# A change to a kernel

A Trainium2 kernel in Tile. Each change is traced through the code before it is run; then its result is given, and at the end why.

## The inputs

From the reference program:

~~~python
D_MODEL = 1024
BATCH = 1
SEQ = 2048
DEPTH = 1
N_Q_HEADS = 8
N_KV_HEADS = 2
HEAD_DIM = 64
WINDOW = 128
ATTN_BLOCK = WINDOW
ROPE_THETA = 10000.0
MLSTM_HEADS = 4
MLSTM_HEAD_DIM = 128
MLSTM_CHUNK = 64
CONV_WIDTH = 4
D_FF = -(-8 * D_MODEL // (3 * 256)) * 256
NORM_EPS = 1e-6
ATTN_Q_WIDTH = N_Q_HEADS * HEAD_DIM
ATTN_KV_WIDTH = N_KV_HEADS * HEAD_DIM
MLSTM_WIDTH = MLSTM_HEADS * MLSTM_HEAD_DIM
IN_SPLIT_SIZES = (ATTN_Q_WIDTH, ATTN_KV_WIDTH, ATTN_KV_WIDTH,
                  MLSTM_WIDTH, MLSTM_WIDTH, MLSTM_WIDTH, MLSTM_WIDTH,
                  MLSTM_HEADS, MLSTM_HEADS, D_MODEL, D_MODEL)
IN_WIDTH = sum(IN_SPLIT_SIZES)
kernel_name = 'hybrid_swa_sink_mlstm_gated_block'
~~~

The reference program's inputs, by name, type and shape:

~~~text
x: float32 [1, 2048, 1024]
c: float32 [1, 1024]
positions: int32 [1, 2048]
w_ada: float32 [1, 1024, 6144]
b_ada: float32 [1, 6144]
g_pre_mix: float32 [1, 1024]
g_post_mix: float32 [1, 1024]
w_in: float32 [1, 1024, 4872]
b_if: float32 [1, 8]
conv_w: float32 [1, 4, 1024]
conv_b: float32 [1, 1024]
attn_sinks: float32 [1, 8]
mlstm_norm_w: float32 [1, 512]
w_branch_attn: float32 [1, 512, 1024]
w_branch_mlstm: float32 [1, 512, 1024]
w_out: float32 [1, 1024, 1024]
g_pre_ffn: float32 [1, 1024]
g_post_ffn: float32 [1, 1024]
w_ffn_gate: float32 [1, 1024, 2816]
w_ffn_up: float32 [1, 1024, 2816]
w_ffn_down: float32 [1, 2816, 1024]
~~~

## The kernel

This version passes the check below. Parts that the changes do not touch are left out, as marked.

~~~python
import math
from contextlib import ExitStack
import numpy as np
import concourse.bass as bass
import concourse.tile as tile
from concourse import mybir
from concourse.masks import make_identity
F32 = mybir.dt.float32
F32R = mybir.dt.float32r
I32 = mybir.dt.int32
U32 = mybir.dt.uint32
AF = mybir.ActivationFunctionType
# ... lines 13 to 15 left out
P = 128
S = 2048
D = 1024
KD = D // P
TB = 512
NT = TB // P
NBLK = S // TB
FF = 2816
NFF = FF // P
T2 = 1024
# ... lines 26 to 28 left out
MH, MD = 4, 128
# ... lines 30 to 40 left out
PI = math.pi
def _parts(value, bits):
    out, rest = [], value
    for b in bits:
        if b is None:
            out.append(float(np.float32(rest)))
            break
        e = math.floor(math.log2(abs(rest))) if rest else 0
        q = 2.0 ** (e - b + 1)
        part = math.floor(rest / q) * q
        out.append(part)
        rest -= part
    return out
def decoder_block(ctx: ExitStack, tc: tile.TileContext, a: dict, out: bass.AP, dbg=None):
    nc = tc.nc
    V, A, G, T = nc.vector, nc.scalar, nc.gpsimd, nc.tensor
    x_d = a["x"][0]
    w_in = a["w_in"][0]
    p1, p1k = ExitStack(), ExitStack()
    const = ctx.enter_context(tc.tile_pool(name="const", bufs=1))
    const.tile([P, 8], F32, name="const_end")
    small = ctx.enter_context(tc.tile_pool(name="small", bufs=2))
    small.tile([P, 8], F32, name="small_end", bufs=1)
    wpool = ctx.enter_context(tc.tile_pool(name="wpool", bufs=2))
    hpool = ctx.enter_context(tc.tile_pool(name="hpool", bufs=1))
# ... lines 66 to 73 stand in the diff
    def nm(s):
        uid[0] += 1
        return f"{s}{uid[0]}"
    def acc_tile():
        return ps_acc.tile([P, 512], F32, tag="acc", name=nm("acc"))
    def mix_tile():
        return ps_mix.tile([P, 512], F32, tag="mix", name=nm("mix"))
    def tx(shape, dtype=F32):
        return tpool.tile(shape, dtype, tag="tx", name=nm("tx"), bufs=6)
    def tm(shape, dtype=F32):
        return mpool.tile(shape, dtype, tag="tm", name=nm("tm"), bufs=9)
    def big(shape, dtype=F32):
        t = bpool.tile([P, 2048], dtype, tag="big", name=nm("big"))
        return t.rearrange("p (k c) -> p k c", k=shape[0])
    w_ada = a["w_ada"][0]
    def load_x(src, big, i):
        xb = big([2, D])
        nc.sync.dma_start(xb, src[i * 256:(i + 1) * 256, :].rearrange("(t p) c -> p t c", p=P))
        return xb
    def load_ada(c0, n):
        kn = 2048 // n
        raws = {0: [], 1: []}
        for k0 in range(0, KD, 4):
            for part in (0, 1):
                if k0 % kn == 0:
                    raws[part].append(big([kn, n]))
# ... lines 100 to 102 left out
    x_first = [load_x(x_d, big, 0)]
# ... lines 104 to 116 left out
    x_first.append(load_x(x_d, big, 1))
# ... lines 118 to 125 left out
    ada_raws = {c0: load_ada(c0, n) for c0, n, _ in ADA[:ADA_AHEAD[0]]}
# ... lines 127 to 137 left out
    V.tensor_scalar(cneg, mt_prev, NEG, None, op0=ALU.mult)
# ... lines 139 to 160 left out
    now = [0.0]
    streams = []
    def mm(o, lhsT, rhs, start, stop, resumed=False):
        n = int(np.prod(rhs.shape[1:]))
        now[0] += max(110.0, n * 0.422) if rhs.dtype == F32R else max(218.0, n * 1.7)
        T.matmul(o, lhsT=lhsT, rhs=rhs, start=start, stop=stop, skip_group_check=resumed)
    def transpose(o, i):
        now[0] += 110.0
# ... lines 169 to 186 stand in the diff
    def finish(sts):
        for st in sts:
            while not st[2]:
                now[0] = max(now[0], min(q[0] for q in streams))
                tick()
    RAWC = KD * 264
    def raw_tile(shape):
        n = int(np.prod(shape))
        t = wpool.tile([P, RAWC], F32, tag="raw", name=nm("raw"))
        return t[:, :n].rearrange("p (k c) -> p k c", k=shape[0])
    def split_tile(name):
        return wpool.tile([P, 1024], F32R, tag="split", name=nm(name), bufs=4)
    def split(src, shape, pair_heads=False, eng=V):
# ... lines 200 to 203 left out
        if pair_heads:
            for k in range(shape[0]):
# ... lines 206 to 208 left out
                eng.tensor_tensor(lk, sv, hk.bitcast(F32), op=ALU.subtract)
        else:
            A.copy(hv, src)
            eng.tensor_tensor(lv, src, hv.bitcast(F32), op=ALU.subtract)
        return hv, lv
    class Raw:
        def __init__(self, load):
            self.load, self.tile, self.left = load, None, 0
    class Piece:
        def __init__(self, raw, view, shape, mms, pair_heads=False):
# ... lines 219 to 221 left out
    def mm3(ps, l, r, first, last):
        mm(ps, l[0], r[0], first, False)
        mm(ps, l[0], r[1], False, False)
        mm(ps, l[1], r[0], False, last)
    def raw_cols(w, nk, c0, n):
        def load():
            t = raw_tile([nk, n])
            nc.sync.dma_start(t, w[:, c0:c0 + n].rearrange("(k p) c -> p k c", p=P))
            return t
        return Raw(load)
    def raw_rows(w, k0, nk, c0):
        def load():
            t = raw_tile([nk, 512])
            nc.sync.dma_start(t, w[k0 * P:(k0 + nk) * P, c0:c0 + 512].rearrange("(k p) c -> p k c", p=P))
            return t
        return Raw(load)
# ... lines 238 to 250 left out
    def token_group(srcs, nk, n, lhs, evac, pair_heads=False, stagger=1):
# ... lines 252 to 254 left out
        def make(si, k0, kc):
            def mms(wt):
                if not acc:
                    acc.extend(acc_tile() for _ in range(NT))
                held.append((wt, k0, kc))
                if len(srcs) - stagger <= si < len(srcs) - 1:
                    return
                for t in range(NT):
                    for w_, k0_, kc_ in held:
                        for j in range(kc_):
                            kk = k0_ + j
                            mm3(acc[t][:, :n], lhs(kk, t), (w_[0][:, j, :], w_[1][:, j, :]), kk == 0, kk == nk - 1)
# ... lines 267 to 271 left out
        for si, (raw, view, k0, kc) in enumerate(srcs):
            yield Piece(raw, view, [kc, n], make(si, k0, kc), pair_heads)
    def srcs_rows(w, nk, c0):
        for k0 in range(0, nk, 4):
            kn = min(4, nk - k0)
# ... lines 277 to 279 left out
    def run(items, between):
        items = list(items)
        pieces = [p for p in items if isinstance(p, Piece)]
        raws = []
        for p in pieces:
            if p.raw not in raws:
                raws.append(p.raw)
        nload = nsplit = 0
        done = 0
        def advance():
            nonlocal nload, nsplit
            while True:
                alive = sum(1 for r in raws[max(0, nload - 3):nload] if r.left)
                if nload < len(raws) and alive < 2:
                    between.get(nload, lambda: None)()
                    raws[nload].tile = raws[nload].load()
                    nload += 1
                    continue
                if nsplit < len(pieces) and nsplit < done + 2 and pieces[nsplit].raw.tile is not None:
# ... lines 299 to 305 left out
        for it in items:
            if not isinstance(it, Piece):
                it()
                continue
            for _ in it.mms(it.wt):
                tick()
            tick()
# ... lines 313 to 320 left out
    gg_m = mpool.tile([P, D], F32, name="gg_m")
    gg_f_d = tc.dram_tile([P, D], F32, name="gg_f_d")
    def ada_tail(acc, part, ch, kind):
        c0 = part * D + ch * 256
        ps = mix_tile()
        if kind in ("scale", "shift"):
            for j in range(2):
                mm(ps[:, j:j + 1], acc[:, j * P:(j + 1) * P], ones[:, 0:1], True, True)
            for j in range(2):
                t = ch * 2 + j
                if kind == "scale":
                    dst, g = (s1, "g_pre_mix") if part == 1 else (s2, "g_pre_ffn")
                    V.scalar_tensor_tensor(dst[:, t:t + 1], ps[:, j:j + 1], b1[:, part * 8 + t:part * 8 + t + 1],
                                           col(g, t), op0=ALU.add, op1=ALU.mult)
                else:
                    dst = sh1 if part == 0 else sh2
                    V.tensor_tensor(dst[:, t:t + 1], ps[:, j:j + 1], col("b_ada", part * 8 + t), op=ALU.add)
        else:
            g = "g_post_mix" if part == 2 else "g_post_ffn"
            gb = tx([P, 256])
            nc.sync.dma_start(gb, a[g][:, ch * 256:(ch + 1) * 256].to_broadcast([P, 256]))
            mm(ps[:, :256], ones, acc, True, True)
            if part == 2:
                V.tensor_tensor(gg_m[:, ch * 256:(ch + 1) * 256], ps[:, :256], gb, op=ALU.mult)
# ... lines 345 to 354 left out
    def ada_first(c0, n, raws, on_pe):
        t0, nt = c0 // P, n // P
        acc = [tm([P, n]) for _ in range(2)]
        pt = mix_tile()
# ... lines 359 to 367 left out
        for part in (0, 1):
            r = 1 if part in on_pe else P
            for j in range(nt):
                mm(pt[:, part * 8 + j:part * 8 + j + 1], acc[part][:r, j * P:(j + 1) * P], ones[:r, 0:1], True, True)
        V.tensor_tensor(sh1[:, t0:t0 + nt], pt[:, :nt], col("b_ada", t0, nt), op=ALU.add)
        V.tensor_tensor(s1[:, t0:t0 + nt], pt[:, 8:8 + nt], b1[:, 8 + t0:8 + t0 + nt], op=ALU.add)
        V.tensor_tensor(s1[:, t0:t0 + nt], s1[:, t0:t0 + nt], col("g_pre_mix", t0, nt), op=ALU.mult)
    def ada_stream(parts, gap):
        for part, kind in parts:
            for ch in range(4):
                c0 = part * D + ch * 256
                acc = small.tile([P, 256], F32, tag="acc_ada", name=nm("acc_ada"), bufs=1)
                for k0 in range(0, KD, 2):
                    raw = tx([P, 2, 256])
                    nc.sync.dma_start(raw, w_ada[:, c0:c0 + 256].rearrange("(p k) c -> p k c", k=KD)[:, k0:k0 + 2, :])
                    ada_terms(acc, raw, k0, 2)
                    yield gap
                if kind == "gate":
                    br = tx([1, 256])
                    nc.sync.dma_start(br, a["b_ada"][:, c0:c0 + 256])
                    V.tensor_tensor(acc[0:1, :], acc[0:1, :], br, op=ALU.add)
                    yield gap
                ada_tail(acc, part, ch, kind)
                yield gap
    def rsqrt_of_sumsq(ss, n, r=None):
        ms = small.tile([P, 4], F32, tag="ms", name=nm("ms"), bufs=4)
        V.tensor_scalar(ms[:, :n], ss, 1.0 / D, EPS, op0=ALU.mult, op1=ALU.add)
        if r is None:
            r = small.tile([P, 4], F32, tag="rs", name=nm("rs"), bufs=6)
# ... lines 397 to 399 left out
    def hprep(key, src, big, s_c, sh_c, first=False):
# ... lines 401 to 404 left out
        xbs = x_first if first else [load_x(src, big, i) for i in range(2)]
        for i in range(2):
            xb = xbs[i]
            ss = small.tile([P, 4], F32, tag="ss", name=nm("ss"), bufs=4)
            for t in range(2):
                for hf in range(2):
                    junk = tx([P, 512])
                    A.activation(junk, xb[:, t, hf * 512:(hf + 1) * 512], AF.Square, accum_out=ss[:, 2 * hf + t:2 * hf + t + 1])
            V.tensor_tensor(ss[:, 0:2], ss[:, 0:2], ss[:, 2:4], op=ALU.add)
            r = rsqrt_of_sumsq(ss[:, 0:2], 2)
            for t in range(2):
# ... lines 416 to 419 left out
                xs.append(xb[:, t, :])
        yield L_X
        for k in range(KD):
            ps = mix_tile()
            for t in range(NT):
                transpose(ps[:, t * P:(t + 1) * P], xs[t][:, k * P:(k + 1) * P])
            A.activation(hi[:, k, :], ps, AF.Identity, scale=s_c[:, k:k + 1], bias=sh_c[:, k:k + 1])
            v = tx([P, 512])
            A.activation(v, ps, AF.Identity, scale=s_c[:, k:k + 1], bias=sh_c[:, k:k + 1])
# ... lines 429 to 435 stand in the diff
                st["ss"] = small.tile([P, 8], F32, tag="ss8", name=nm("ss8"), bufs=2)
                st["keep"] = keep([NT, 512])
# ... lines 438 to 447 stand in the diff
            sx = small.tile([P, 2], F32, tag="sx", name=nm("sx"), bufs=4)
# ... lines 449 to 454 stand in the diff
                else:
# ... lines 456 to 461 stand in the diff
        for hf in range(2):
# ... lines 463 to 469 stand in the diff
    x1 = [tc.dram_tile([TB, D], F32, name=f"x1_{b}") for b in range(NBLK)]
    def rope_tables(b):
        def t_():
            return tx([P, NT, 32])
        y, t1, t2, fr = t_(), t_(), t_(), t_()
        V.tensor_tensor(y, inv_freq.unsqueeze(1).to_broadcast([P, NT, 32]),
                        pos[:, b * NT:(b + 1) * NT].unsqueeze(2).to_broadcast([P, NT, 32]), op=ALU.mult)
        MAG = 1.5 * 2.0 ** 23
        def rnd(dst, src, step, scale=None):
            if scale is None:
                V.tensor_scalar(dst, src, MAG * step, None, op0=ALU.add)
            else:
                V.tensor_scalar(dst, src, scale, MAG * step, op0=ALU.mult, op1=ALU.add)
            V.tensor_scalar(dst, dst, -MAG * step, None, op0=ALU.add)
        first = True
        for e in (20, 8):
            rnd(t1, y, 2.0 ** e)
            V.tensor_tensor(y, y, t1, op=ALU.subtract)
# ... lines 488 to 493 left out
            rnd(t2, t1, 1.0, scale=fa * sc)
            V.scalar_tensor_tensor(t2, t1, fa * sc, t2, op0=ALU.mult, op1=ALU.subtract)
            if first:
                V.tensor_copy(fr, t2)
            else:
                V.tensor_tensor(fr, fr, t2, op=ALU.add)
            V.scalar_tensor_tensor(fr, t1, fb * sc, fr, op0=ALU.mult, op1=ALU.add)
            V.scalar_tensor_tensor(fr, t1, fc * sc, fr, op0=ALU.mult, op1=ALU.add)
            first = False
        rnd(t1, fr, 1.0)
        V.tensor_tensor(fr, fr, t1, op=ALU.subtract)
        p1, p2, p3 = _parts(2.0 * PI, (12, 12, None))
        def reduce_(z):
            rnd(t1, z, 1.0, scale=1.0 / (2.0 * PI))
            for p_ in (p1, p2, p3):
                V.scalar_tensor_tensor(z, t1, -p_, z, op0=ALU.mult, op1=ALU.add)
# ... lines 510 to 514 left out
        V.scalar_tensor_tensor(t2, y, -1.0, y, op0=ALU.mult, op1=ALU.min)
        sin = small.tile([P, NT, 32], F32, tag="sin", name=nm("sin"), bufs=1)
        cos = small.tile([P, NT, 32], F32, tag="cos", name=nm("cos"), bufs=1)
        A.activation(sin, y, AF.Sin)
        A.activation(cos, t2, AF.Sin, bias=half_pi[:, 0:1])
# ... lines 520 to 522 left out
    vat = kvp.tile([P, NT + 1, P], F32, name="vat")
    vmt = kvp.tile([P, NT, MH, MD + 1], F32, name="vmt")
    for t in range(NT):
# ... lines 526 to 528 left out
    gt = kvp.tile([P, NT, 36], F32, name="gt")
# ... lines 530 to 536 left out
    def c_tile(n):
        C[n] = kvp.tile([P, MH, MD + 1], F32, tag="cst", name=nm("cst"), bufs=3)
        return C[n]
    hp0 = hprep(0, x_d[0:TB, :], big, s1, sh1, first=True)
    next(hp0)
    tables = {}
    def first_h(c0, n, on_pe):
        ada_first(c0, n, ada_raws[c0], on_pe)
        for _ in range(n // P):
            next(hp0)
    w_ba = a["w_branch_attn"][0]
    w_bm = a["w_branch_mlstm"][0]
    def block(b):
        R = {}
        def lhs_h(kk, t):
            return tuple(p_[:, kk, t * P:(t + 1) * P] for p_ in H[b])
        def rhs_h(kk):
            return tuple(p_[:, kk, :] for p_ in H[b])
        def big_of(key, dtype=F32):
            if key not in R:
                R[key] = big([4, TB], dtype)
            return R[key]
        def rope(ps, heads, t):
# ... lines 560 to 573 left out
            V.tensor_tensor(yy[:, :, 0, :], yy[:, :, 0, :], zz[:, :, 0, :], op=ALU.subtract)
            (G if heads == HKV else V).tensor_tensor(yy[:, :, 1, :], yy[:, :, 1, :], zz[:, :, 1, :], op=ALU.add)
            return y
        def q_stream(t, y):
            yield L_ROPE
            qth, qtl = big_of("qth", F32R), big_of("qtl", F32R)
            pt = mix_tile()
            for j in range(GQ):
                transpose(pt[:, j * P:(j + 1) * P], y[:, j * P:(j + 1) * P])
            pv = pt.rearrange("p (j t) -> p j t", j=GQ)
            hi = qth[:, :, t * P:(t + 1) * P]
            A.activation(hi, pv, AF.Copy, scale=HD ** -0.5)
            V.scalar_tensor_tensor(qtl[:, :, t * P:(t + 1) * P], pv, HD ** -0.5, hi.bitcast(F32), op0=ALU.mult, op1=ALU.subtract)
        R["qk"] = []
        def evac_q(t, ps):
            R["qk"].append(spawn(q_stream(t, rope(ps, HQ, t))))
        yield from token_group(srcs_rows(w_in, KD, C_Q), KD, 512, lhs_h, evac_q, pair_heads=True)
        def carry():
            if b > 0:
                V.tensor_copy(kth[:, :P], kth[:, TB:TB + P].bitcast(F32))
                V.tensor_copy(ktl[:, :P], ktl[:, TB:TB + P].bitcast(F32))
                V.tensor_copy(vat[:, 0, :], vat[:, NT, :])
        yield carry
        def load_kv():
            raw = raw_tile([KD, 264])
            nc.sync.dma_start(raw[:, :, :256], w_in[:, C_K:C_K + 256].rearrange("(k p) c -> p k c", p=P))
            nc.sync.dma_start(raw[:, :, 256:], w_in[:, C_IF:C_IF + 8].rearrange("(k p) c -> p k c", p=P))
            return raw
        def k_stream(t, y):
            yield L_ROPEK
            pt = mix_tile()
            transpose(pt[:, :P], y)
            hi = kth[:, (t + 1) * P:(t + 2) * P]
            A.copy(hi, pt[:, :P])
            V.tensor_tensor(ktl[:, (t + 1) * P:(t + 2) * P], pt[:, :P], hi.bitcast(F32), op=ALU.subtract)
        def evac_kv(t, ps):
# ... lines 610 to 612 left out
            R["qk"].append(spawn(k_stream(t, rope(ps, HKV, t))))
        raw_kv = Raw(load_kv)
        yield from token_group([(raw_kv, (lambda r, j=j: r[:, j:j + 2, :]), j, 2) for j in range(0, KD, 2)], KD, 264, lhs_h, evac_kv)
        def gates():
            fv = gt[:, :, 32:36]
            e_, u_, d_, l_, n_ = [small.tile([P, NT, 4], F32, tag=f"sp{i}", name=nm("sp"), bufs=1) for i in range(5)]
# ... lines 619 to 623 left out
            V.tensor_tensor(d_, e_, d_, op=ALU.subtract)
            V.reciprocal(n_, u_)
            V.tensor_tensor(d_, d_, n_, op=ALU.mult)
            V.tensor_tensor(l_, l_, d_, op=ALU.add)
            V.scalar_tensor_tensor(fv, fv, 0.0, l_, op0=ALU.min, op1=ALU.subtract)
            yield L_GATE
            pg = mix_tile()
            for t in range(NT):
# ... lines 632 to 637 left out
            for t in range(NT):
# ... lines 639 to 643 left out
            V.tensor_tensor(rw[0:4, :], ig, bc_, op=ALU.subtract)
            V.tensor_tensor(rw[32:36, :], bc_, mrow[:, 1:], op=ALU.subtract)
            V.tensor_scalar(rw[64:68, :], mrow[:, 1:], -1.0, None, op0=ALU.mult)
            sm = small.tile([MH, 8], F32, tag="sm", name=nm("sm"), bufs=1)
# ... lines 648 to 653 left out
            mp = small.tile([P, MH, 8], F32, tag="mp", name=nm("mp"), bufs=1)
# ... lines 655 to 657 left out
            for t in range(NT):
                transpose(pc_[:, t * 68:(t + 1) * 68], rw[:, t * P:(t + 1) * P])
            cl = small.tile([P, NT, 3, 4], F32, tag="cl", name=nm("cl"), bufs=1)
            pv_ = pc_[:, :NT * 68].rearrange("p (t w) -> p t w", t=NT)
            for i in range(3):
                V.tensor_copy(cl[:, :, i, :], pv_[:, :, 32 * i:32 * i + 4])
            ex = small.tile([P, 3, NT, MH], F32, tag="ex", name=nm("ex"), bufs=1)
# ... lines 665 to 670 left out
        def attention(t):
# ... lines 672 to 681 left out
            banks = {}
            sc = {g: tm([P, GQ, P]) for g in range(2)}
            for jj in range(2):
                for g in range(2):
                    banks[g, jj] = mix_tile()
                for u in range(2):
                    j = 2 * jj + u
                    for lt, rt, st_, sp_ in ((qth, kth, True, False), (qth, ktl, False, False), (qtl, kth, False, True)):
                        for g in range(2):
                            pr = slice(g * 64, (g + 1) * 64)
                            mm(banks[g, jj][:, u * 256 + k0:u * 256 + 256], lt[pr, j, qs], rt[pr, ks], st_, sp_)
                for g in range(2):
                    bv = banks[g, jj].rearrange("p (u k) -> p u k", u=2)
                    dst = sc[g][:, 2 * jj:2 * jj + 2, :]
                    A.copy(dst, bv[:, :, P:])
                    mk = m_prev.bitcast(U32).unsqueeze(1).to_broadcast([P, 2, P])
                    V.copy_predicated(dst, mk, negc.unsqueeze(1).to_broadcast([P, 2, P]) if first else bv[:, :, :P])
# ... lines 699 to 705 left out
            V.tensor_tensor(es, sinks, mx, op=ALU.subtract)
# ... lines 707 to 717 left out
            for g in range(2):
                pt = mix_tile()
                for j in range(GQ):
                    transpose(pt[:, j * P:(j + 1) * P], sc[g][:, j, :])
                pc = tm([P, GQ, P])
                ptv = pt.rearrange("p (j q) -> p j q", j=GQ)
                V.tensor_tensor(pc, ptv, mt_cur.unsqueeze(1).to_broadcast([P, GQ, P]), op=ALU.mult)
                pcs.append(pc)
                if not first:
                    pp = tm([P, GQ, P])
                    V.tensor_tensor(pp, ptv, mt_prev.unsqueeze(1).to_broadcast([P, GQ, P]), op=ALU.mult)
                    pps.append(pp)
                yield L_PT if g == 0 else L_PV
            yps = mix_tile()
            for src_, tt, st_, sp_ in ((pcs, t + 1, True, first), (pps, t, False, True)):
                for g, p_ in enumerate(src_):
                    mm(yps[g * 64:(g + 1) * 64, :], vat[:, tt, g * 64:(g + 1) * 64], p_.rearrange("p j q -> p (j q)"), st_, sp_)
            now[0] -= 1500.0
            yv = yps.rearrange("p (j q) -> p j q", j=GQ)
            A.copy(yah[:, :, qs], yv)
            V.tensor_tensor(yal[:, :, qs], yv, yah[:, :, qs].bitcast(F32), op=ALU.subtract)
# ... lines 739 to 742 left out
        def stage2():
            finish(R["qk"])
            R["att"] = [spawn(attention_pair((0, 2)), L_QK), spawn(attention_pair((1, 3)), L_QK + L_ATT2)]
            R["gs"] = [spawn(gates(), L_QK)]
            if b == 0:
                R["ada_m"] = [spawn(ada_stream([(2, "gate")], 5000.0))]
# ... lines 749 to 755 left out
        def evac_qk(i, ps):
# ... lines 757 to 766 left out
            dst = big_of("qm" if i < 4 else "km")[:, i % 4, :]
# ... lines 768 to 775 left out
        def chunk_state(c):
# ... lines 777 to 779 left out
            n_ = b * NT + c
            Cnew = c_tile(n_ + 1)
# ... lines 782 to 793 left out
            if n_ > 0:
# ... lines 795 to 800 left out
            pcn = [mix_tile() for _ in range(2)]
            for hh in range(MH):
                mm(pcn[hh // 2][:, (hh % 2) * 129:(hh % 2) * 129 + 129], kw[:, hh, :], vmt[:, c, hh, :], True, True)
            for hh in range(MH):
                o = pcn[hh // 2][:, (hh % 2) * 129:(hh % 2) * 129 + 129]
                if n_ == 0:
                    V.tensor_copy(Cnew[:, hh, :], o)
                else:
                    V.scalar_tensor_tensor(Cnew[:, hh, :], C[n_][:, hh, :], ex[:, 2, c, hh:hh + 1], o, op0=ALU.mult, op1=ALU.add)
        def chunk_out(c):
# ... lines 811 to 814 left out
            n_ = b * NT + c
# ... lines 816 to 822 left out
            st = small.tile([P, MH, 6], F32, tag="st", name=nm("st"))
            mv = small.tile([P, MH, 2], F32, tag="mv", name=nm("mv"))
            vr = small.tile([P, MH], F32, tag="vr", name=nm("vr"))
            pn = [mix_tile() for _ in range(2)]
            for hh in range(MH):
                o = pn[hh // 2][:, (hh % 2) * 129:(hh % 2) * 129 + 129]
                if n_ > 0:
                    mm(o, qs_[:, hh, :], C[n_][:, hh, :], True, False)
                mm(o, wd[:, hh, :], vmt[:, c, hh, :], n_ == 0, True)
            for hh in range(MH):
                V.bn_stats(st[:, hh, :], pn[hh // 2][:, (hh % 2) * 129:(hh % 2) * 129 + P])
            for h2 in range(2):
                V.tensor_copy(den[:, 2 * h2:2 * h2 + 2], pn[h2][:, :258].rearrange("p (u w) -> p u w", u=2)[:, :, P])
            for hh in range(MH):
                V.bn_aggr(mv[:, hh, :], st[:, hh, :])
# ... lines 838 to 847 left out
            for hh in range(MH):
                o = pn[hh // 2][:, (hh % 2) * 129:(hh % 2) * 129 + P]
                V.tensor_scalar(ym[:, hh, :], o, mv[:, hh, 0:1], cf[:, hh:hh + 1], op0=ALU.subtract, op1=ALU.mult)
# ... lines 851 to 857 left out
            V.tensor_tensor(yml[:, :, cs], yt, ymh[:, :, cs].bitcast(F32), op=ALU.subtract)
        def mlstm():
            outs = []
            for c in range(NT):
                yield from chunk_state(c)
                outs.append(spawn(chunk_out(c), L_OUT))
                yield L_STATE
            R["outs"] = outs
        def stage4():
            for i in range(2):
                A.activation(R["ga", i], R["ga", i], AF.Sigmoid)
            R["ml"] = [spawn(mlstm(), L_ML)]
        yield stage4
        def branch_tiles(w, perm, rhs, evac):
            for i0 in range(0, KD, 4):
                def load(i0=i0):
                    raw = raw_tile([4, 512])
                    if perm:
                        for g in range(2):
                            nc.sync.dma_start(raw[g * 64:(g + 1) * 64],
                                              w[g * 256:(g + 1) * 256, i0 * P:i0 * P + 512].rearrange("(j d) c -> d j c", d=64))
                    else:
                        nc.sync.dma_start(raw, w[:, i0 * P:i0 * P + 512].rearrange("(k p) c -> p k c", p=P))
                    return raw
                raw = Raw(load)
                for i2 in range(0, 4, 2):
                    def mms(wt, i=i0 + i2):
                        hi, lo = rhs()
                        for j in range(2):
                            ps = acc_tile()
                            for kk in range(4):
                                mm3(ps, tuple(p_[:, kk, j * P:(j + 1) * P] for p_ in wt), (hi[:, kk, :], lo[:, kk, :]), kk == 0, kk == 3)
# ... lines 890 to 899 left out
        def stage5():
            finish(R["ml"])
            finish(R["outs"])
            if b + 1 == NBLK:
                finish(R_ada[1:])
                finish([F["hc"]])
                open_hc()
                for n_, i_ in (("11", 0), ("11", 1), ("21", 0), ("21", 1), ("T2", 0), ("T2", 1), ("T4", 0)):
                    fetch(n_, i_)
# ... lines 909 to 911 left out
        def evac_m(i, ps):
# ... lines 913 to 916 left out
            A.copy(hi, g_)
            G.tensor_tensor(lo, g_, hi.bitcast(F32), op=ALU.subtract)
        yield from branch_tiles(w_bm, False, lambda: (R["ymh"], R["yml"]), evac_m)
        def stage6():
            if b == 0:
                finish(R["ada_m"])
                R_ada.append(spawn(ada_stream([(4, "scale"), (3, "shift")], 9000.0)))
# ... lines 924 to 939 stand in the diff
        yield last[-1]
        if b + 1 < NBLK:
            yield lambda: finish([R["hp"]])
    R_ada = []
    PROD = (("11", "11"), ("12", "21"), ("S2", "T2"), ("22", "T4"), ("S1", "T1"), ("S3", "T3"), ("S4", "22"))
    IN_X = (0, 2, 4, 6)
# ... lines 946 to 952 stand in the diff
        return F["pool"].tile([P, TB], F32, tag="w", name=nm("w"), bufs=16)
    def quad(t):
        return t.rearrange("p (k c) -> p k c", k=4)
    def split_unit(src, hi=None, lo=None):
        if hi is None:
            t = split_tile("hl")
            hi, lo = t[:, :TB], t[:, TB:]
        v = (lambda t: quad(t)) if len(src.shape) == 3 else (lambda t: t)
        A.copy(v(hi), src)
        V.tensor_tensor(v(lo), src, v(hi).bitcast(F32), op=ALU.subtract)
        return hi, lo
# ... lines 964 to 969 stand in the diff
        parts = [p for p in items if isinstance(p, Part)]
        raws = []
        for p in parts:
            if p.raw not in raws:
                raws.append(p.raw)
        nload = nprep = done = 0
        made = {}
        def advance(most=len(parts)):
            nonlocal nload, nprep
            while True:
                alive = sum(1 for r in raws[max(0, nload - 3):nload] if r.left)
                if nload < len(raws) and alive < 2:
                    raws[nload].tile = raws[nload].load()
                    nload += 1
                    continue
                if nprep < most and nprep < done + parts[nprep].ahead and parts[nprep].raw.tile is not None:
                    p = parts[nprep]
                    made[nprep] = p.prep()
                    p.raw.left -= 1
                    nprep += 1
                    continue
                return
        yield advance
        for it in items:
            if not isinstance(it, Part):
# ... lines 995 to 1003 stand in the diff
    def open_hc():
        p1k.close()
        hcp = ctx.enter_context(tc.tile_pool(name="hcp", bufs=1, side="right", reuse_waits="tile"))
        for name, tag in (("11", "hhi"), ("21", "hlo")):
            t = hpool.tile([P, KD, TB], F32R, tag=tag, name=f"hc{name}")
            HC[name] = t[:, :4, :], t[:, 4:, :]
        t2h, t2l, t4h = [hcp.tile([P, 4, TB], F32R, name=f"hc{x}") for x in ("T2h", "T2l", "T4h")]
        hcp.tile([P, 8], F32, name="hc_end")
        HC["T2"] = t2h, t2l
        HC["T4"] = [t4h, None]
        HC["T1"], HC["T3"], HC["22"] = [None, None], [None, None], [None, None]
    def hc_part(name, i):
        if HC[name][i] is None:
            HC[name][i] = big([4, TB], F32R)
        return HC[name][i]
    hc_d = tc.dram_tile([P, len(NAMES), 2, 4, TB], F32, name="hc_d")
    def ob():
        return opool.tile([P, TB], F32, tag="ob", name=nm("ob"), bufs=5)
    def fetch(name, i):
        nc.sync.dma_start(hc_part(name, i).bitcast(F32), hc_d[:, NAMES.index(name), i])
    STAGED, PLACED = True, False
    def h_combine(b2, staged, gap):
        def put(name, k, v):
            if staged:
                t = opool.tile([P, 2, TB], F32R, tag="os", name=nm("os"), bufs=1)
                split_unit(v, t[:, 0, :], t[:, 1, :])
# ... lines 1030 to 1035 stand in the diff
            x_ = t.rearrange("p (t c) -> p t c", t=4)
            nc.sync.dma_start(x_, x1[b2 * 2 + i][:, c0:c0 + P].rearrange("(t p) c -> p t c", p=P))
            return x_
        def scaled(x_, i):
            t0 = b2 * 8 + i * 4
            V.tensor_tensor(x_, x_, rx[:, t0:t0 + 4].unsqueeze(2).to_broadcast([P, 4, P]), op=ALU.mult)
        def turned(x_, k, half):
            kk = k + 4 * half
            ps = mix_tile()
            for t in range(4):
                transpose(ps[:, t * P:(t + 1) * P], x_[:, t, :])
# ... lines 1047 to 1091 stand in the diff
        def q(kh, nh):
            return raw.tile[:, kh * 4:kh * 4 + 4, nh * P:(nh + 1) * P]
        def make(name):
            def prep():
                if name == "11":
                    src = q(0, 0)
                elif name == "12":
                    src = q(1, 0)
                elif name == "22":
                    src = q(1, 1)
                else:
                    if name == "S2":
                        st["S1"], st["S2"] = quad(unit()), quad(unit())
                        V.tensor_tensor(st["S1"], q(0, 1), q(1, 1), op=ALU.add)
                        V.tensor_tensor(st["S2"], st["S1"], q(0, 0), op=ALU.subtract)
                        t = st["S2"]
                    elif name == "S1":
                        t = st["S1"]
                    else:
                        t = q(0, 1) if name == "S3" else q(1, 0)
                        V.tensor_tensor(t, *((q(0, 0), t) if name == "S3" else (t, st["S2"])), op=ALU.subtract)
# ... lines 1113 to 1115 left out
        return [make(x) for x, _ in PROD]
    def pair_parts(w, p, done):
        raw = raw_cols2(w, p)
        R = {}
        def make(i, prep):
            B = PROD[i][1]
            def mms(wt):
# ... lines 1123 to 1129 left out
                for kk in range(4):
                    l, r = (hi[:, kk, :], lo[:, kk, :]), tuple(t[:, kk, :] for t in HC[B])
# ... lines 1132 to 1135 left out
                combine(i, ps, R, unit, done)
            pt = Part(raw, prep, mms)
            pt.ahead = 4
            return pt
        for i, prep in enumerate(a_operands(raw)):
# ... lines 1141 to 1161 left out
        else:
            done("12", ps, True)
    def raw_cols2(w, p):
        def load():
            t = raw_tile([KD, 256])
            nc.sync.dma_start(t, w[:, p * 256:(p + 1) * 256].rearrange("(k p) c -> p k c", p=P))
            return t
        return Raw(load)
# ... lines 1170 to 1183 stand in the diff
    def gate_up(b2):
        late = None
        for p in range(NP):
            g = {}
            def done_g(qd, t, in_psum, g=g):
                g[qd] = unit()
                A.activation(g[qd], t, AF.Sigmoid)
                V.tensor_tensor(g[qd], t, g[qd], op=ALU.mult)
            def done_u(qd, t, in_psum, p=p, g=g):
                V.tensor_tensor(g[qd], t, g[qd], op=ALU.mult)
                names = {"11": "11", "12": "21", "21": "12", "22": "22"}
                F["a", names[qd]] = g[qd]
                if qd != "12":
                    nc.sync.dma_start(as_d[b2][:, IDX[names[qd]], p, :], g[qd])
                    return
                g["all"] = {n: F.pop(("a", n)) for n in ("11", "12", "21", "22")}
            def a_sums(p=p, g=g):
                a_ = g["all"]
                s1_, s2_, s4_ = unit(), unit(), unit()
                V.tensor_tensor(s1_, a_["21"], a_["22"], op=ALU.add)
                V.tensor_tensor(a_["21"], a_["11"], a_["21"], op=ALU.subtract)
                V.tensor_tensor(s2_, s1_, a_["11"], op=ALU.subtract)
                V.tensor_tensor(s4_, a_["12"], s2_, op=ALU.subtract)
# ... lines 1207 to 1212 stand in the diff
                yield late
            yield from gp[2:4]
            if b2 == 0:
                yield load
            yield from gp[4:] + up[:3]
            if b2 == 0:
                yield sums
            yield from up[3:]
            late = a_sums
        yield late
    IDX = {x: i for i, (x, _) in enumerate(PROD)}
    def down(b2):
        last = b2 + 1 == NB2
        R = [dict() for _ in range(NT)]
        Y = {}
        def load_ab(i, p0, n):
            def load():
                t = raw_tile([4, TB])
                nc.sync.dma_start(t[:, 0:n, :], as_d[b2][:, i, p0:p0 + n, :])
                bn = PROD[i][1]
                if bn[0] == "T":
                    nc.sync.dma_start(t[:, 2:2 + n, :], ws_d[:, int(bn[1]) - 1, p0:p0 + n, :])
                else:
                    kh, nh = int(bn[0]) - 1, int(bn[1]) - 1
                    nc.sync.dma_start(t[:, 2:2 + n, :], wdn[p0 * 256:(p0 + n) * 256, nh * TB:(nh + 1) * TB]
                                      .rearrange("(k h p) c -> h p k c", h=2, p=P)[kh])
                return t
            return Raw(load)
        ss = {}
        def done(t):
            def go(qd, y, in_psum):
                row, half = int(qd[0]) - 1, int(qd[1]) - 1
                tok = row * NT + t
                if tok not in ss:
                    ss[tok] = small.tile([P, 2], F32, tag="ss2", name=nm("ss2"), bufs=8)
                junk = unit()
                A.activation(junk, y, AF.Square, accum_out=ss[tok][:, half:half + 1])
                o = junk if in_psum else y
                V.tensor_tensor(o, y, F["gg"][:, half * TB:(half + 1) * TB], op=ALU.mult)
                Y[tok, half] = o
                if (tok, 1 - half) not in Y:
                    return
                s = small.tile([P, 1], F32, tag="ss1", name=nm("ss1"), bufs=4)
                V.tensor_tensor(s, ss[tok][:, 0:1], ss[tok][:, 1:2], op=ALU.add)
                r = rsqrt_of_sumsq(s, 1)
                blk, r0 = b2 * 2 + row, t * P
                for h2 in range(2):
                    c = slice(h2 * TB, (h2 + 1) * TB)
                    xr = unit()
                    nc.sync.dma_start(xr, x1[blk][r0:r0 + P, c])
                    V.scalar_tensor_tensor(xr, Y.pop((tok, h2)), r[:, 0:1], xr, op0=ALU.mult, op1=ALU.add)
                    nc.sync.dma_start(out[b2 * T2 + row * TB + r0:b2 * T2 + row * TB + r0 + P, c], xr)
            return go
        def make(raw, i, p, j):
            def prep():
                return split_unit(raw.tile[:, j, :]) + split_unit(raw.tile[:, 2 + j, :])
            def mms(ab):
                ah, al, bh, bl = ab
                if p == 0:
                    for t in range(NT):
# ... lines 1273 to 1276 left out
                for t in range(NT):
                    ps = R[t]["X" if i in IN_X else "Y"]
                    c = slice(t * P, (t + 1) * P)
                    mm(ps, ah[:, c], bh, p == 0 and i in (0, 1, 3, 5), False, True)
                    mm(ps, ah[:, c], bl, False, False, True)
                    mm(ps, al[:, c], bh, False, p == NP - 1, True)
                    yield
                    if p == NP - 1:
                        combine(i, ps, R[t], unit, done(t))
            pt = Part(raw, prep, mms, weave=i in IN_X)
            pt.ahead = 2
# ... lines 1288 to 1294 stand in the diff
                n = min(2, NP - p0)
# ... lines 1296 to 1308 stand in the diff
                yield lambda: tables.update({0: rope_tables(0)})
            yield lambda ch=ch: first_h(*ch)
        for b in range(NBLK):
            yield from block(b)
    def program2():
        yield rest_of_hc
        for b2 in range(NB2):
            yield from gate_up(b2)
            yield from down(b2)
    second = run2(program2())
    F["ahead"] = next(second)
    run(program(), {i: lambda i=i: ada_raws.update({c0: load_ada(c0, n) for c0, n, _ in ADA[ADA_AHEAD[i - 1]:ADA_AHEAD[i]]}) for i in (1, 2)})
    open_ffn()
    for _ in second:
        pass
_INS = ["x", "c", "positions", "w_ada", "b_ada", "g_pre_mix", "g_post_mix", "w_in", "b_if", "conv_w", "conv_b",
        "attn_sinks", "mlstm_norm_w", "w_branch_attn", "w_branch_mlstm", "w_out", "g_pre_ffn", "g_post_ffn",
# ... lines 1326 to 1342 left out
~~~

## The check

Each version is built for the chip and then run in the instruction-level simulator with its race detector on. The run must end, and the outputs must be finite and agree with the reference within bounds. A version can fail by a data race, a semaphore race, a deadlock, NaN or inf, wrong values, a read of memory that it has not written, or a refusal by the build. The simulator fills memory that was never written with NaN and refuses most reads of bytes that still belong to an earlier tile. Tile gives a tile its slot at its first write; tiles of one tag take their slots in the order in which the code first writes them, while other ready work may be reordered; a deadlock over slots is found when the kernel is built. The race detector takes semaphore waits and drains, with what follows from them, as order. Queue order serves between TensorE's matmuls and transposes, except in the row-tile case below; on another engine it does not order a compute instruction's write after an earlier compute instruction's read, whatever the distance. It also counts as data races, when nothing orders them, two engines on one PSUM bank and 32-partition quadrant, reads included; two matmuls from different row tiles of one tiling mode into one bank and quadrant; and two Pool instructions in which different Q7 cores both read or both write the same 16 partitions, the cores being counted from each operand's start partition. A wait on an engine's compute instruction covers its earlier compute instructions. Most reads of SBUF or PSUM bytes last written under another tensor's name are refused, padding included.

## Change 1, to the kernel above

~~~diff
--- before.py
+++ after.py
@@ -66,8 +66,8 @@
     bpool = ctx.enter_context(tc.tile_pool(name="bpool", bufs=9))
     ps_acc = ctx.enter_context(tc.tile_pool(name="ps_acc", bufs=4, space=PSUM))
     ps_mix = ctx.enter_context(tc.tile_pool(name="ps_mix", bufs=4, space=PSUM))
+    mpool = p1.enter_context(tc.tile_pool(name="mpool", bufs=1))
     tpool = p1.enter_context(tc.tile_pool(name="tpool", bufs=1))
-    mpool = p1.enter_context(tc.tile_pool(name="mpool", bufs=1))
     opool = ctx.enter_context(tc.tile_pool(name="opool", bufs=1, side="right"))
     kvp = p1k.enter_context(tc.tile_pool(name="kvp", bufs=1, side="right"))
     uid = [0]
@@ -169,18 +169,20 @@
         k = i.shape[0]
         T.transpose(o, i, ident[:k, :k])
     def spawn(gen, delay=0.0):
-        st = [now[0] + delay, gen, False]
+        st = [now[0] + delay, gen, False, False]
         streams.append(st)
         return st
     def step(st):
         try:
-            st[0] = now[0] + next(st[1])
+            r = next(st[1])
+            r, st[3] = r if isinstance(r, tuple) else (r, False)
+            st[0] = now[0] + r
         except StopIteration:
             st[2] = True
             streams.remove(st)
-    def tick():
+    def tick(banks=True):
         while True:
-            due = [st for st in streams if st[0] <= now[0]]
+            due = [st for st in streams if st[0] <= now[0] and (banks or not st[3])]
             if not due:
                 return
             step(min(due, key=lambda st: st[0]))
@@ -429,7 +431,7 @@
             (G if first else V).tensor_tensor(lo[:, k, :], v, hi[:, k, :].bitcast(F32), op=ALU.subtract)
             yield L_HT
     rx = const.tile([P, S // P], F32, name="rx")
-    def residual_out(nk, lhs, w, keep, resid, gg, dst, t0):
+    def residual_out(nk, lhs, w, keep, resid, gg, dst, t0, late=None):
         st = {}
         def evac(hf, t, ps):
             if not st:
@@ -438,10 +440,20 @@
             ss = st["ss"]
             junk = tx([P, 512])
             A.activation(junk, ps, AF.Square, accum_out=ss[:, hf * 4 + t:hf * 4 + t + 1])
-            y = st["keep"][:, t, :] if hf == 0 else tx([P, 512])
+            if late is not None and hf and not t:
+                st["keep2"] = keep([NT, 512])
+            y = st["keep"][:, t, :] if hf == 0 else tx([P, 512]) if late is None else st["keep2"][:, t, :]
             V.tensor_tensor(y, ps, gg[:, hf * 512:(hf + 1) * 512], op=ALU.mult)
             if hf == 0:
                 return
+            rest = norm_and_add(t, y)
+            if late is None:
+                for _ in rest:
+                    pass
+            else:
+                late.append(rest)
+        def norm_and_add(t, y):
+            ss = st["ss"]
             s = small.tile([P, 1], F32, tag="ss1", name=nm("ss1"), bufs=4)
             V.tensor_tensor(s, ss[:, t:t + 1], ss[:, 4 + t:5 + t], op=ALU.add)
             r = rsqrt_of_sumsq(s, 1)
@@ -449,6 +461,7 @@
             for h2 in range(2):
                 c = slice(h2 * 512, (h2 + 1) * 512)
                 xr = resid(t, c)
+                yield 4000.0
                 y0 = y if h2 else st["keep"][:, t, :]
                 if h2:
                     V.scalar_tensor_tensor(xr, y0, r[:, 0:1], xr, op0=ALU.mult, op1=ALU.add)
@@ -456,6 +469,7 @@
                     A.activation(y0, y0, AF.Copy, scale=r[:, 0:1])
                     G.tensor_tensor(xr, y0, xr, op=ALU.add)
                 nc.sync.dma_start(dst[t * P:(t + 1) * P, c], xr)
+                yield 2000.0
                 A.activation(y0, xr, AF.Square, accum_out=sx[:, h2:h2 + 1])
             V.tensor_tensor(sx[:, 0:1], sx[:, 0:1], sx[:, 1:2], op=ALU.add)
             rsqrt_of_sumsq(sx[:, 0:1], 1, rx[:, t0 + t:t0 + t + 1])
@@ -463,7 +477,7 @@
             yield from token_group(srcs_rows(w, nk, hf * 512), nk, 512, lhs, lambda t, ps, hf=hf: evac(hf, t, ps))
     def load_rows(src):
         def rows(t, c):
-            xr = tx([P, 512])
+            xr = unit() if "pool" in F else tx([P, 512])
             nc.sync.dma_start(xr, src[t * P:(t + 1) * P, c])
             return xr
         return rows
@@ -924,16 +938,17 @@
             if b == 1:
                 finish(R_ada)
                 R_ada.append(spawn(ada_stream([(5, "gate")], 12000.0)))
-                R["hc"] = spawn(h_combine(0, STAGED, 9500.0), 20000.0)
+                R["hc"] = spawn(h_combine(0, STAGED, 8500.0), 20000.0)
                 F["hc"] = R["hc"]
             if b + 1 < NBLK:
                 R["hp"] = spawn(hprep(b + 1, x_d[(b + 1) * TB:(b + 2) * TB, :], big, s1, sh1))
                 tables[b + 1] = rope_tables(b + 1)
         yield stage6
         if b + 1 == NBLK:
-            yield lambda: [fetch(n_, i_) for n_, i_ in (("T4", 1), ("T1", 0), ("T1", 1), ("T3", 0))]
+            yield lambda: [fetch(n_, i_) for n_, i_ in (("T4", 1), ("T1", 0), ("T1", 1))]
         last = list(residual_out(KD, lambda kk, t: tuple(R[m, kk // 4][:, kk % 4, t * P:(t + 1) * P] for m in ("mh", "ml")),
-                                 a["w_out"][0], big, load_rows(x_d[b * TB:(b + 1) * TB, :]), gg_m, x1[b], b * NT))
+                                 a["w_out"][0], big, load_rows(x_d[b * TB:(b + 1) * TB, :]), gg_m, x1[b], b * NT,
+                                 F["rest"] if b + 1 == NBLK else None))
         yield from last[:-1]
         if b + 1 == NBLK:
             yield lambda: F["ahead"](2)
@@ -946,7 +961,7 @@
     wg, wu, wdn = a["w_ffn_gate"][0], a["w_ffn_up"][0], a["w_ffn_down"][0]
     NB2 = S // T2
     HC = {}
-    F = {}
+    F = {"rest": []}
     as_d = [tc.dram_tile([P, 7, NP, TB], F32, name=f"as_d{i}") for i in range(NB2)]
     ws_d = tc.dram_tile([P, 4, NP, TB], F32, name="ws_d")
     def unit():
@@ -964,6 +979,7 @@
     class Part:
         def __init__(self, raw, prep, mms, weave=False):
             self.raw, self.prep, self.mms, self.weave = raw, prep, mms, weave
+            self.before = lambda: None
             raw.left += 1
     def run2(items):
         items = list(items)
@@ -995,9 +1011,9 @@
                 it()
                 continue
             advance()
+            it.before()
             for _ in it.mms(made.pop(done)):
-                if it.weave:
-                    tick()
+                tick(it.weave)
             done += 1
             advance()
     NAMES = ("11", "21", "T2", "T4", "T1", "T3", "22")
@@ -1030,6 +1046,7 @@
                 nc.sync.dma_start(hc_d[:, NAMES.index(name), :, k, :], t.bitcast(F32))
             else:
                 split_unit(v, hc_part(name, 0)[:, k, :], hc_part(name, 1)[:, k, :])
+                F["put"].add((name, k))
         def load(k, half, i):
             t = ob()
             c0 = (k + 4 * half) * P
@@ -1047,45 +1064,44 @@
             q = ob()
             A.activation(q, ps, AF.Identity, scale=s2[:, kk:kk + 1], bias=sh2[:, kk:kk + 1])
             return q
+        QUADS = ((0, 0), (0, 1), (1, 0), (1, 1))
+        order = [(k, half, i) for k in range(4) for half, i in QUADS]
+        x_ = load(*order[0])
+        yield gap
         for k in range(4):
             q = {}
-            for half, i, name in ((0, 0, "11"), (0, 1, "12")):
-                x_ = load(k, half, i)
-                yield gap
+            for half, i in QUADS:
                 scaled(x_, i)
-                yield gap
-                q[name] = turned(x_, k, half)
-                yield gap
+                yield gap, True
+                q[f"{half + 1}{i + 1}"] = turned(x_, k, half)
+                if (half, i) != (1, 1):
+                    x_ = load(*order[order.index((k, half, i)) + 1])
+                    yield gap
+            t1 = ob()
+            V.tensor_tensor(t1, q["12"], q["11"], op=ALU.subtract)
+            yield gap
+            put("11", k, q.pop("11"))
+            V.tensor_tensor(q["12"], q["22"], q["12"], op=ALU.subtract)
+            yield gap
             t2 = ob()
-            V.tensor_tensor(t2, q["12"], q["11"], op=ALU.subtract)
-            put("11", k, q.pop("11"))
+            V.tensor_tensor(t2, q["22"], t1, op=ALU.subtract)
+            put("21", k, q["21"])
             yield gap
-            put("T1", k, t2)
-            x_ = load(k, 1, 1)
+            V.tensor_tensor(q["21"], q["21"], t2, op=ALU.subtract)
+            put("T2", k, t2)
             yield gap
-            scaled(x_, 1)
+            put("T4", k, q.pop("21"))
+            if k < 3:
+                x_ = load(k + 1, 0, 0)
             yield gap
-            q["22"] = turned(x_, k, 1)
+            put("T1", k, t1)
             yield gap
-            V.tensor_tensor(t2, q["22"], t2, op=ALU.subtract)
-            V.tensor_tensor(q["12"], q["22"], q["12"], op=ALU.subtract)
             put("T3", k, q.pop("12"))
             yield gap
             put("22", k, q.pop("22"))
-            x_ = load(k, 1, 0)
-            yield gap
-            scaled(x_, 0)
-            put("T2", k, t2)
-            yield gap
-            q21 = turned(x_, k, 1)
-            yield gap
-            put("21", k, q21)
-            V.tensor_tensor(t2, q21, t2, op=ALU.subtract)
-            yield gap
-            put("T4", k, t2)
             yield gap
     def rest_of_hc():
-        for n_, i_ in (("T3", 1), ("22", 0), ("22", 1)):
+        for n_, i_ in (("T3", 0), ("T3", 1), ("22", 0), ("22", 1)):
             fetch(n_, i_)
     def a_operands(raw):
         st = {}
@@ -1170,14 +1186,14 @@
     def down_weights(p):
         st = {}
         def load():
+            if not p:
+                finish(F["rest"])
             st["raw"] = big([2, D])
-            nc.sync.dma_start(st["raw"], wdn[p * 256:(p + 1) * 256, :].rearrange("(k p) c -> p k c", p=P))
+            tc.keep_in_program_order(nc.sync.dma_start(st["raw"], wdn[p * 256:(p + 1) * 256, :].rearrange("(k p) c -> p k c", p=P)))
         def sums():
             q = {f"{k + 1}{h + 1}": st["raw"][:, k, h * TB:(h + 1) * TB] for k in range(2) for h in range(2)}
-            V.tensor_tensor(q["11"], q["12"], q["11"], op=ALU.subtract)
-            V.tensor_tensor(q["12"], q["22"], q["12"], op=ALU.subtract)
-            V.tensor_tensor(q["22"], q["22"], q["11"], op=ALU.subtract)
-            V.tensor_tensor(q["21"], q["21"], q["22"], op=ALU.subtract)
+            for o, x, y in (("11", "12", "11"), ("12", "22", "12"), ("22", "22", "11"), ("21", "21", "22")):
+                tc.keep_in_program_order(V.tensor_tensor(q[o], q[x], q[y], op=ALU.subtract))
             for i, n in enumerate(("11", "22", "12", "21")):
                 nc.sync.dma_start(ws_d[:, i, p, :], q[n])
         return load, sums
@@ -1207,6 +1223,9 @@
                 for n, t_ in (("S1", s1_), ("S3", a_["21"]), ("S2", s2_), ("S4", s4_)):
                     nc.sync.dma_start(as_d[b2][:, IDX[n], p, :], t_)
             gp, up = list(pair_parts(wg, p, done_g)), list(pair_parts(wu, p, done_u))
+            if b2 and p == 0:
+                for i, pt in enumerate(gp):
+                    pt.before = lambda i=i: placed(PROD[i][1])
             load, sums = down_weights(p)
             yield from gp[:2]
             if late:
@@ -1288,7 +1307,8 @@
             return pt
         if not last:
             def next_h():
-                F["hp"] = spawn(h_combine(b2 + 1, PLACED, 3800.0), 4000.0)
+                F["put"] = set()
+                F["hp"] = spawn(h_combine(b2 + 1, PLACED, 3000.0))
             yield next_h
         for i in range(7):
             for p0 in range(0, NP, 2):
@@ -1296,13 +1316,18 @@
                 raw = load_ab(i, p0, n)
                 for j in range(n):
                     yield make(raw, i, p0 + j, j)
-        if not last:
-            yield lambda: finish([F["hp"]])
+    def placed(name):
+        st = F["hp"]
+        while (name, 3) not in F["put"]:
+            now[0] = max(now[0], st[0])
+            step(st)
     def open_ffn():
         p1.close()
         F["pool"] = ctx.enter_context(tc.tile_pool(name="fpool", bufs=1, reuse_waits="tile"))
+        unit()
         F["gg"] = F["pool"].tile([P, D], F32, name="gg_f")
         nc.sync.dma_start(F["gg"], gg_f_d)
+        F["rest"] = [spawn(r, 1000.0 + i * 4000.0) for i, r in enumerate(F["rest"])]
     def program():
         for i, ch in enumerate(ADA):
             if i == 3:
~~~

### Trace

1. Hunks in order.
- `mpool` opens before `tpool`: the placement of two phase-1 pools swaps.
- `spawn`/`step`/`tick` gain a fourth field, a "needs a PSUM bank" flag taken from tuple yields.
- `residual_out` gains `late`: a second `keep([NT, 512])` (tag "big") and a generator `norm_and_add`.
- `load_rows` uses `unit()` once `F["pool"]` exists.
- `h_combine(0, ...)` has gap 8500 instead of 9500, still with delay 20000. One early fetch ("T3", 0) moves to `rest_of_hc`.
- `F = {"rest": []}`, `Part.before`, and `tick(it.weave)` instead of `if it.weave: tick()`.
- `h_combine` is reordered: the next `load` is issued directly after `turned`, and a new `t1` tile appears (tag "ob", 5 slots).
- `down_weights` finishes `F["rest"]` and keeps program order. `gate_up(1)` calls `placed`, and `down` no longer finishes `F["hp"]`.
- `open_ffn` calls `unit()` before `gg_f` and spawns the rests.

2. Arithmetic of the new `h_combine`. t1 = 12 - 11 goes to "T1". q12 = 22 - 12 goes to "T3". t2 = 22 - t1 goes to "T2". q21 = 21 - t2 goes to "T4", after `put("21", ...)` has been emitted with the old value. The removed code formed the same four. The key `f"{half + 1}{i + 1}"` gives 11, 12, 21, 22, as before. Values agree.

3. Slots of "ob". Before q22 is written: q11, q12, q21 and x_, four. q22 makes five, and x_ is released by its transposes. t1 makes five with q11, q12, q21, q22. `put("11")` releases q11, so t2 fits. After `put` of T2 and T4, the next x_ is the fourth with q12, q22, t1. Five suffice, and no release depends on a later first write.

4. Slots of "big", 9. In the last `residual_out`, R["mh", 0/1] and R["ml", 0/1] hold 4, the early fetches T4[1], T1[0], T1[1] hold 3, and keep and keep2 hold 2: exactly 9. Dropping ("T3", 0) from the early fetch makes room for keep2. Afterwards T3 and 22 take the four released by mh/ml, again 9. The first `down_weights` load runs `finish(F["rest"])` before its own `big`, so keep and keep2 have their last readers emitted first.

5. Can `tick(False)` take a PSUM bank? In `h_combine` only `turned` calls `mix_tile`, and it always follows `yield gap, True`, so st[3] blocks it outside weave parts. The rests use no bank. `placed` steps regardless of the flag, but a pair in `gate_up` is finished pair by pair. Its bank allocation is left out and no fault is shown there.

6. Does `gate_up(1)` read HC before the write? `it.before()` runs before `it.mms`, and `placed(PROD[i][1])` steps until (name, 3) is in F["put"]. k runs upward, so k = 0..2 were put already. The seven names in PROD are the seven that are put. `F["put"]` is set in `next_h` before the stream starts. Closed.

7. When does `h_combine(0)` read x1 relative to the code that writes it? At b = 1, stage6 spawns it at T0 + 20000, before block 1's `residual_out` has been emitted. Its loads read `x1[b2 * 2 + i]`, so i = 1 reads x1[1], the very tensor which that `residual_out` writes.
 - Writer: `nc.sync.dma_start(dst[t * P:(t + 1) * P, c], xr)` comes only with hf = 1, once token tile t is complete. Each half has 4 t x 8 kk x 3 = 96 matmuls. The moving operand is F32R, n = 512, cost 216. One half is 20,742 and both are about 41,484, so rows 384..511 (t = 3) are written by code emitted at T0 + 41,484 plus whatever other streams add.
 - Reader, before: x1[0] load, gap, scaled, gap, turned, gap, then load(0, 0, 1), hence not before 20000 + 3 x 9500 = 48500. Even with hprep's 32 transposes (3520) the writer ends near 45,000. That was safe.
 - Reader, after: load(0, 0, 0); 8500; scaled; 8500; `turned` and then `x_ = load(*order[...])` in the same step. It is due at 20000 + 17000 = 37000, which is less than 41,484.

8. Might the granularity of ticks close this? `run` ticks at every yield of `mms` and once after each piece. A split tile is [P, 1024], so one piece of width 512 has kc = 2, that is 6 matmuls per t, 1296. If `mms` yields once per t (that line is left out), ticks fall at 1296 n. The first step is at n = 16 (20,736). The next is due at 29,236, n = 23 (29,808). The third is due at 38,308, n = 30 (38,880). The last half's final piece covers n = 29..32 with evacuations t = 0..3, so at n = 30 at least t = 3 has not been emitted, and t = 2 neither. hprep's transposes advance `now` for both and do not give the writer a lead, since they bring the due time on with fewer matmuls done. If `mms` yielded no more than once per piece, the third step would slip to the piece's end. The loop `for _ in it.mms(it.wt): tick()` beside a separate `tick()` suggests several yields.

9. What results? Dependencies follow the order in which accesses are traced. The load of `x1[1][:, c0:c0 + P]` spans all 512 rows, so it waits for the writes of t = 0, 1 traced earlier, and the later write of t = 3 waits for it. Rows 384..511 of the DRAM tile are read while never written. There is no race, since the order exists, but in the wrong direction. `scaled(x_, 1)` reads rx a gap later, when those columns have mostly been written; that adds nothing.

10. Remaining places. The deferred rests write x1[3] and rx before `down_weights(0)` loads, well before `h_combine(1)`. `unit()` in the rests runs after `open_ffn` sets F["pool"]; the generator bodies start only when spawned there. Swapped pools change addresses only; the effect on space and on bytes reused by `fpool` cannot be formed from the printed lines.

11. Weighing. Most new pieces close: slots in steps 3 and 4, `placed` in step 6. The one that does not is the earlier x1[1] load at about T0 + 37,000 to 39,000 against its last write at about T0 + 41,500 or later. It is fixed by program order, hence the same on every schedule, with doubt only about the unseen yield in `token_group`. The forecast is a read of DRAM rows not yet written.

Verdict before the run: it reads memory that it has not written, or goes out of bounds (chance of passing: 33 in 100).

### Result

The version produced NaN or inf.

~~~text
NonfiniteError: x1_1_192 has 65536 nan elements, 100%
~~~

## Trying a fix

Step 7 found this fault. The message's 65536 elements are 512 rows by 128 columns, the shape of `load(0, 0, 1)` on `x1[1]`; 100% NaN shows that it precedes all four row groups' writes. Spawning the stream after block 1's last piece orders it by code.

~~~diff
--- before.py
+++ after.py
@@ -939,6 +939,4 @@
                 finish(R_ada)
                 R_ada.append(spawn(ada_stream([(5, "gate")], 12000.0)))
-                R["hc"] = spawn(h_combine(0, STAGED, 8500.0), 20000.0)
-                F["hc"] = R["hc"]
             if b + 1 < NBLK:
                 R["hp"] = spawn(hprep(b + 1, x_d[(b + 1) * TB:(b + 2) * TB, :], big, s1, sh1))
@@ -954,4 +952,6 @@
             yield lambda: F["ahead"](2)
         yield last[-1]
+        if b == 1:
+            yield lambda: F.update(hc=spawn(h_combine(0, STAGED, 8500.0)))
         if b + 1 < NBLK:
             yield lambda: finish([R["hp"]])
~~~

Block 1's `residual_out` runs its rests at once, so both tensors and their `rx` columns have been written in code before the first load. The stream starts some 21,000 later; its 61 gaps of 8500 may leave steps over, but `finish([F["hc"]])` emits them before any `fetch`. No tile is added. The remaining risk is a second fault in the pool swap, the deferred rests or the slots of the last blocks. Chance of passing: 77 in 100.

The patched version passed the check.

The run confirms that the spawn's place decided the fault; the patched version was not run on a chip. The patch cures the fault and gives up the stream's overlap with block 1's `residual_out`, which the load of `x1[0]` did not need to lose. "some 21,000 later" leaves out hprep: 41,484 + 3,520 - 20,000 is about 25,000. The pool swap and the deferred rests passed only together with the rest.

## Why change 1 failed

Two rules meet here: Tile forms dependencies from the accesses traced so far, and by the check unwritten memory holds NaN. Writes that are traced later can only be ordered after the read. A chip would be harmed too: the emitted order makes it combine whatever bytes the DRAM tile held. The kernel before the change was protected only by its pacing.

The trace in hindsight. The real cause was reached, and step 7 decided it.

Step 9 is false where it says "it waits for the writes of t = 0, 1 traced earlier". Its "Rows 384..511 of the DRAM tile are read while never written" is true but too narrow, since the whole view was unwritten.

The number behind it is in step 8: the third step at "n = 30 (38,880)" leaves out hprep's 3,520. If those transposes have run by then, about (38,300 - 3,520) / 1296 = 27 groups are done, fewer than the 29 before t = 0 completes.

Step 8 also rested on the unseen yield in `mms`. The result does not show how often it yields, only that the load came before the first write. The conclusions of steps 3, 4 and 6 agree with the run, since the patched version keeps those lines and passes.

To carry over. When a paced background stream reads a DRAM tile that foreground code writes, and a change alters its delay or gaps, moves a load to an earlier step or alters when the foreground code writes, recompute the emission time of each of its reads against the last write of the bytes that it reads. Count the clock advanced by every other stream.
